# A change to a kernel

A Trainium2 kernel in raw Bass. Each change is traced through the code before it is run; then its result is given, and at the end why.

## The inputs

From the reference program:

~~~python
D_MODEL = 1024
BATCH = 1
SEQ = 2048
DEPTH = 1
CHUNK = 64
N_META = 16
HEAD_DIM = 64
N_Q_HEADS = 16
N_KV_HEADS = 2
Q_PER_KV = N_Q_HEADS // N_KV_HEADS
ATTN_WIDTH = N_Q_HEADS * HEAD_DIM
KV_WIDTH = N_KV_HEADS * HEAD_DIM
WINDOW = 128
WINDOW_CHUNKS = WINDOW // CHUNK
ROT_DIM = HEAD_DIM // 4
ROPE_THETA = 500000.0
POOL_WINDOWS = (2, 4, 8, 16)
N_POOL_GROUPS = len(POOL_WINDOWS)
POOL_WIDTH = D_MODEL
POOL_GROUP_DIM = POOL_WIDTH // N_POOL_GROUPS
MIX_WIDTH = ATTN_WIDTH + POOL_WIDTH
SPLIT_SIZES = (ATTN_WIDTH, KV_WIDTH, KV_WIDTH, ATTN_WIDTH, POOL_WIDTH, POOL_WIDTH)
IN_WIDTH = sum(SPLIT_SIZES)
SPLIT_POINTS = tuple(int(s) for s in np.cumsum(SPLIT_SIZES)[:-1])
EPS = 1e-6
NEG_INF = -1e30
kernel_name = "hymba_swa_sink_pool_hybrid"
_drawn_inputs = setup_inputs
def setup_inputs(seed: int = 0) -> dict:
    key = jax.random.key(seed)
    ks = jax.random.split(key, 9)
    f32 = jnp.float32
    x = jax.random.normal(ks[0], (BATCH, SEQ, D_MODEL), f32)
    meta_tokens = jax.random.normal(ks[1], (N_META, D_MODEL), f32)
    norm_gain = 1.0 + 0.02 * jax.random.normal(ks[2], (DEPTH, D_MODEL), f32)
    w_in = jax.random.normal(ks[3], (DEPTH, D_MODEL, IN_WIDTH), f32) * (D_MODEL ** -0.5)
    attn_sinks = jax.random.normal(ks[4], (DEPTH, N_Q_HEADS), f32)
    w_pool = jax.random.normal(ks[5], (DEPTH, N_POOL_GROUPS, POOL_GROUP_DIM, POOL_GROUP_DIM), f32) * (POOL_GROUP_DIM ** -0.5)
    pool_scale = 1.0 + 0.1 * jax.random.normal(ks[6], (DEPTH, POOL_WIDTH), f32)
    w_out = jax.random.normal(ks[7], (DEPTH, MIX_WIDTH, D_MODEL), f32) * (MIX_WIDTH ** -0.5)
    final_norm_gain = 1.0 + 0.02 * jax.random.normal(ks[8], (D_MODEL,), f32)
    return {"x": x, "meta_tokens": meta_tokens, "norm_gain": norm_gain, "w_in": w_in,
            "attn_sinks": attn_sinks, "w_pool": w_pool, "pool_scale": pool_scale,
            "w_out": w_out, "final_norm_gain": final_norm_gain}
def setup_inputs(seed=0):
    import zlib
    import numpy as np
    out = dict(_drawn_inputs(seed))
    spreads = {}
    factors = {'meta_tokens': 2.77, 'norm_gain': 5.472, 'attn_sinks': 8.0, 'final_norm_gain': 2.996}
    for name, (base, spread) in spreads.items():
        noise = np.random.default_rng([zlib.crc32(name.encode()), seed]).standard_normal(out[name].shape)
        drawn = base * np.exp(spread * noise) if base else spread * noise
        out[name] = jnp.asarray(drawn.astype(out[name].dtype))
    for name, factor in factors.items():
        out[name] = (out[name] * factor).astype(out[name].dtype)
    return out
~~~

## The kernel

This version passes the check below. Parts that the changes do not touch are left out, as marked.

~~~python
from contextlib import ExitStack
import numpy as np
import concourse.bass as bass
from concourse import mybir
F32 = mybir.dt.float32
F32R = mybir.dt.float32r
ACT = mybir.ActivationFunctionType
ALU = mybir.AluOpType
AXX = mybir.AxisListType.X
P = 128
D = 1024
KT = D // P
SEQ = 2048
META = 16
CH = 64
HD = 64
HALVES = 2
TOK = SEQ // HALVES
NTT = TOK // P
NCH = TOK // CH
TB = 512
NTB = TOK // TB
HT = 8
PT = 8
NG = 4
KEYS = META + 2 * CH
KPITCH = KEYS + META
# ... lines 28 to 31 left out
SCALE = HD ** -0.5
# ... lines 33 to 36 left out
PRODUCTS = 7
# ... lines 38 to 41 left out
TPG = NTT // TG
C_ADDS = PRODUCTS * TPG
# ... lines 44 to 55 left out
def build(nc, x, meta, wa, wu, wb, wp, wq, gain_n, gain_f, consts, ident_d, rot, rot_meta, out):
# ... lines 57 to 62 left out
    with ctx:
# ... lines 64 to 73 left out
        zh, zh_at = place("zh", [P, NTT, KT, P], F32R)
        zl, zl_at = place("zl", [P, NTT, KT, P], F32R)
        rows_in = [at(offset + 4 * TPG * D, name, [P, TPG, NTB, TB]) for name, offset in (("rows0", zh_at), ("rows1", zl_at))]
# ... lines 77 to 87 left out
        rows = [[rows_in[0][:, t, :, :] for t in range(TPG)], [gates[:, NTB * t:NTB * (t + 1), 0:TB] for t in range(TPG)]]
        gainf1 = gates[:, HT - NTB:HT, TB:2 * TB]
# ... lines 90 to 100 left out
        junk = at(pool_at + 12288, "junk", [P, D])
# ... lines 102 to 119 left out
        vtok, vtok_at = place("vtok", [P, NTT, P])
# ... lines 121 to 131 left out
        stat, _ = place("stat", [P, 72])
# ... lines 133 to 137 left out
        mprod, _ = place("mprod", [P, 2 * P])
        assert cursor[0] <= 229344, cursor[0]
        sinks, pscale = cst[:, 10:18], cst[:, 18:26]
        wh, wl = wsplit[:, :, 0, :], wsplit[:, :, 1, :]
        mx, negm, sarg, esink = (stat[:, 8 * i:8 * i + 8] for i in range(4))
        den, dsum, rden, pgate = (stat[:, 8 * i:8 * i + 8] for i in range(4, 8))
        f_ss, f_sd, f_rs = (stat[:, 8 * i:8 * i + 4] for i in range(3))
# ... lines 145 to 150 stand in the diff
        PTB, PTM = (SPARE, OB), PB[0]
        def sem(name):
            return ctx.enter_context(nc.semaphore(name))
        x_last, x_part = sem("x_last"), sem("x_part")
        ident_in = sem("ident_in")
        const_in = sem("const_in")
        meta_in = sem("meta_in")
        gn_first, gn_in = sem("gn_first"), sem("gn_in")
        gf_in = sem("gf_in")
# ... lines 160 to 164 left out
        out_last = sem("out_last")
# ... lines 166 to 180 left out
        o_done, o_gate = sem("o_done"), sem("o_gate")
        ks_in = sem("ks_in")
        vw_in = sem("vw_in")
        u_in, u_sum, u_pool, u_halo = (sem("u_" + n) for n in ("in", "sum", "pool", "halo"))
        gs_hi, gs_lo, gs_first = sem("gs_hi"), sem("gs_lo"), sem("gs_first")
        c_done, h_add, r_copy = sem("c_done"), sem("h_add"), sem("r_copy")
        t_in, t_step, wt_out = sem("t_in"), sem("t_step"), sem("wt_out")
# ... lines 188 to 193 stand in the diff
        cu_in = [sem(f"cu_in{i}") for i in range(4)]
        cp_in = [sem(f"cp_in{i}") for i in range(2)]
        cu_hi, cu_lo, cp_hi, cp_lo = sem("cu_hi"), sem("cu_lo"), sem("cp_hi"), sem("cp_lo")
        cm_done, cm_sb = sem("cm_done"), sem("cm_sb")
        wc_out = [sem(f"wc_out{i}") for i in range(2)]
        p_gate = sem("p_gate")
# ... lines 200 to 213 left out
        def quarter(z, tokens, rows):
            return z[:, 4 * tokens:4 * tokens + 4, 4 * rows:4 * rows + 4, :]
# ... lines 216 to 239 left out
        def queries(j, half):
            return qk[:, half * NCH // 2:(half + 1) * NCH // 2, 1 + j, :]
# ... lines 242 to 249 left out
        ANEW = [True, True, False, True, False, False, False]
        def c_bank(p, t):
            return ps[:, BANK[p] + t, :]
        def step_done(eng, h, s):
# ... lines 254 to 256 left out
            else:
                eng.wait_ge(c_done, C_ADDS * h + TPG * (p + 1))
# ... lines 259 to 288 left out
        def _(sp):
            def load(b, slot, src, size=1024, slot_first=False):
                if not slot_first:
                    sp.wait_ge(w_lo, b - 1)
                sp.dma_start(wraw[:, slot, 0:size], src).then_inc(w_in[slot], 16)
            def load_pool(g):
                if g >= 2:
                    sp.wait_ge(cp_lo, g - 1)
                sp.dma_start(cpraw[:, g % 2, :], wp[g]).then_inc(cp_in[g % 2], 16)
                for ct in range(2):
                    i = 2 * g + ct
                    if i >= 4:
                        sp.wait_ge(cu_lo, i - 3)
                    sp.dma_start(curaw[:, i % 4, :], wu[g, ct]).then_inc(cu_in[i % 4], 16)
            load_pool(0)
            load_pool(1)
            for t in range(2):
                sp.dma_start(xr[:, t, :], x[0, t]).then_inc(x_first[t], 16)
            sp.dma_start(gainn[:, :], gain_n).then_inc(gn_first, 16)
            load_pool(2)
            load_pool(3)
            for t in range(2, 4):
                sp.dma_start(xr[:, t, :], x[0, t]).then_inc(x_first[t], 16)
            load(0, 0, wa[0], slot_first=True)
            load(1, 1, wa[1], slot_first=True)
            for h in range(HALVES):
# ... lines 315 to 317 left out
                def gates_out(j):
                    sp.wait_ge(pb_free[0], FREES * h + j + 1 + CREDIT)
                    sp.wait_ge(pb_free[1], FREES * h + j + 1 + CREDIT)
                    sp.dma_start(gd[j], gstage[:, :]).then_inc(g_out, 16)
# ... lines 322 to 325 left out
                def gates_back(c):
                    cols = slice(4 * CH * c, 4 * CH * (c + 1))
                    sp.dma_start(gates[:, 0:HT - 1, cols], gd[:, :, cols].rearrange("j p t -> p j t")).then_inc(g_back, 16)
                for i in range(1, 1 + PAIR0):
# ... lines 330 to 333 left out
                    if i == 1:
                        sp.wait_ge(z_hi, NTT * (h + 1))
                        sp.wait_ge(z_lo, NTT * (h + 1))
                        for part, z in enumerate((zh, zl)):
                            sp.dma_start(za[part].rearrange("p t (k c) -> p t k c", c=P), quarter(z, 1, 0).bitcast(F32)).then_inc(za_out, 16)
                for b in range(NBLK):
                    sp.wait_ge(w_lo, block_s(h, b) - 1)
                    for half, (jj, prod) in enumerate(STREAM[2 * b:2 * b + 2]):
                        if prod > 3:
                            sums_out(sp, jj)
                        sp.dma_start(wraw[:, b % 2, half * TB:half * TB + TB], weight_of(PAIR0 + jj, prod)).then_inc(ws_in[b % 2], 16)
                    gates_behind(b)
                if h == 0:
                    composed(sp)
# ... lines 348 to 350 left out
                sp.wait_ge(g_out, 16 * (HT - 1) * (h + 1))
                sp.wait_ge(x_done, NPROD * h + place_of(HT - 1, 6) + 1)
                gates_back(0)
                sp.wait_ge(x_done, NPROD * h + place_of(HT - 1, 5) + 1)
                for part, z in enumerate((zh, zl)):
                    sp.dma_start(quarter(z, 1, 0).bitcast(F32), za[part].rearrange("p t (k c) -> p t k c", c=P)).then_inc(za_back, 16)
# ... lines 357 to 361 left out
                with sp.Fori(1, NG) as g:
                    for r in range(2):
                        load(block_b(h, g, r), r, wc[g, r])
                    for r in range(2):
                        load(block_b(h, g, 2 + r), r, wb[g, r])
                for p, (_, w_src) in enumerate(FACTORS):
                    if h == 0 and p == 2:
                        sp.wait_ge(wt_out, 16 * 2 * KT)
# ... lines 370 to 383 stand in the diff
            gp = nc.gpsimd
            gp.memset(warm[:, :].bitcast(F32), 0.0).then_inc(zero_r, 1)
            gp.dma_start(ident[:, :], ident_d).then_inc(ident_in, 16)
            gp.dma_start(cst[:, :], consts).then_inc(const_in, 16)
            gp.dma_start(rotm[:, :, :], rot_meta).then_inc(const_in, 16)
            gp.dma_start(meta_rows[:, :], meta).then_inc(meta_in, 16)
            gp.memset(kw[:, :], 0.0).then_inc(s_done, CREDIT)
            gp.memset(vw[:, 0, :], 0.0).then_inc(o_gate, CREDIT)
            gp.memset(vw[:, 1, :], 0.0).then_inc(o_done, CREDIT)
            def load_tables(h):
                gp.dma_start(cos_t[:, :], rot[h, 0]).then_inc(rot_tab, 16)
                gp.dma_start(sin_t[:, :], rot[h, 1]).then_inc(rot_tab, 16)
            def store_row(h, tg, t):
                pool.wait_ge(f_out, NTT * h + TPG * tg + t + 1)
                gp.dma_start(out[h, TPG * (1 - tg) + t].rearrange("p (b n) -> p b n", n=TB), rows[tg][t]).then_inc(out_done[tg], 16)
            def store_product(g):
                pool.wait_ge(cm_sb, 2 * g + 2)
                for dt in range(2):
                    gp.dma_start(wc[g, dt], cout[:, g % 2, dt, :]).then_inc(wc_out[g % 2], 16)
            def load_rows(h, t):
                pool.wait_ge(z_t, NTT * h + t - 4 + 1)
                gp.dma_start(xr[:, t - 4, :], x[h, t]).then_inc(x_in[t - 4], 16)
            FIRST, EARLY = 4, 2
            def weights_in(i):
# ... lines 408 to 410 left out
                for tile in range(2):
                    gp.dma_start(qk[:, NCH // 2 * tile:NCH // 2 * (tile + 1), slot, :],
                                 chunks(wa[2 + 2 * (PAIR0 + i // 2) + tile])[:, i % 2:NCH:2, :]).then_inc(ta_in[slot], 16)
            def weights_sum(i):
# ... lines 415 to 417 left out
                for k, (o, a, b) in enumerate(((b11, b12, b11), (b12, b22, b12), (b22, b22, b11), (b21, b21, b22))):
                    gp.tensor_tensor(o, a, b, ALU.subtract).then_inc(ta_step, 1)
                    pool.wait_ge(ta_step, 4 * i + k + 1)
                gp.dma_start(chunks(wat[i // 2].rearrange("p q n -> p (q n)"))[:, i % 2:2 * NCH:2, :], qk[:, :, slot, :]).then_inc(ta_out[slot], 16)
# ... lines 422 to 424 left out
            for h in range(HALVES):
# ... lines 426 to 432 left out
                else:
                    for t in range(4, NTT):
# ... lines 435 to 445 left out
                def times_cos(r):
                    settle(pool)
                    pool.wait_ge(rot_sw, r + 1)
                    gp.tensor_tensor(rotsrc[:, :], rotsrc[:, :], cos_t[:, :], ALU.mult).then_inc(rot_cos, 1)
                times_cos((1 + HT) * h)
                if h == 0:
                    pool.wait_ge(km_sw, 1)
                    gp.tensor_tensor(km[:, :], km[:, :], rotm[:, 0, :], ALU.mult).then_inc(km_chain, 1)
                    gp.tensor_tensor(kms[:, :], kms[:, :], rotm[:, 1, :], ALU.mult).then_inc(km_chain, 1)
                    pool.wait_ge(km_chain, 2)
                    gp.tensor_tensor(km[:, :], km[:, :], kms[:, :], ALU.add).then_inc(km_chain, 1)
# ... lines 457 to 459 left out
                    for end in (slice(0, META), slice(KPITCH - META, KPITCH)):
                        gp.tensor_copy(kw[:, end], km[:, :]).then_inc(km_done, 1)
                    pool.wait_ge(m_ev, 2)
                    for kv in range(2):
                        last = gp.tensor_tensor(vmm[:, META * kv:META * kv + META], vm[:, :], cst[:, kv:kv + 1].to_broadcast([P, META]), ALU.mult)
                    last.then_inc(vmm_r, 1)
# ... lines 466 to 468 left out
                def window_keys(pair, slot):
                    settle(pool)
                    pool.wait_ge(s_done, NCH * h + 2 * pair + slot + CREDIT)
                    gp.tensor_copy(kw[:, META + CH * slot:META + CH * slot + CH], qk[:, 2 * pair + slot, 0, :]).then_inc(ks_in, 1)
# ... lines 473 to 477 left out
                def quarters_in(i):
                    if i > 0:
                        pool.wait_ge(wt_out, 16 * i)
                    cols = slice(i % 4 * TB // 2, (i % 4 + 1) * TB // 2)
                    gp.dma_start(tq[:, :, :], wq[:, i // 4, :, cols].rearrange("q p n -> p q n")).then_inc(t_in, 16)
                def quarters_sum(i):
                    b11, b12, b21, b22 = (tq[:, q, :] for q in range(4))
                    pool.wait_ge(t_in, 16 * (i + 1))
                    for k, (o, a, b) in enumerate(((b11, b12, b11), (b12, b22, b12), (b22, b22, b11), (b21, b21, b22))):
                        gp.tensor_tensor(o, a, b, ALU.subtract).then_inc(t_step, 1)
                        pool.wait_ge(t_step, 4 * i + k + 1)
                    cols = slice(i % 4 * TB // 2, (i % 4 + 1) * TB // 2)
                    gp.dma_start(wt[:, i // 4, :, cols].rearrange("q p n -> p q n"), tq[:, :, :]).then_inc(wt_out, 16)
                pool.wait_ge(rot_done, (1 + HT) * (h + 1))
                gp.memset(ubuf[:, 0:PRE - META], 0.0).then_inc(u_halo, 1)
# ... lines 493 to 508 left out
                gp.tensor_tensor(gsl_first[:, :], gates[:, 0, 0:TB], gsh[:, 0, :].bitcast(F32), ALU.subtract).then_inc(gs_first, 1)
# ... lines 510 to 512 left out
                gp.dma_start(gainf[:, :], gain_f).then_inc(gf_in, 16)
                if h + 1 < HALVES:
                    gp.dma_start(gainn[:, :], gain_n).then_inc(gn_in, 16)
                    pool.wait_ge(p_gate, PT * (h + 1))
                    load_tables(h + 1)
                for tg in (1, 0):
                    for t in range(TPG):
                        gp.dma_start(rows_in[tg][:, t, :, :], x[h, TPG * (1 - tg) + t].rearrange("p (b n) -> p b n", n=TB)).then_inc(res_in[tg], 16)
                if h + 1 < HALVES:
                    pool.wait_ge(c_used, C_MID * h + 1)
                    pool.wait_ge(wt_out, 16 * 2 * KT)
                    for t in range(TPG):
# ... lines 525 to 530 stand in the diff
                pool.wait_ge(out_done[tg], 16 * TPG * (HALVES - tg))
        @block.scalar
        def _(act):
            sc = nc.scalar
            def split_hi(h, pos, slot, size=1024, after_a=False):
                if isinstance(pos, tuple):
                    b = block_c(h, *pos)
# ... lines 538 to 542 left out
                sc.activation(wh[:, slot, 0:size], wraw[:, slot, 0:size], ACT.Copy).then_inc(w_hi, 1)
            def square(src, junk, acc):
                return sc.activation(junk, src, ACT.Square, scale=1.0 / 32.0, accum_out=acc)
            def z_head(h, t):
# ... lines 547 to 550 left out
                square(xr[:, t % 4, :], junk[:, :], ssq[:, t % 4:t % 4 + 1]).then_inc(z_ssq, 1)
                act.wait_ge(z_ssq, NTT * h + t + 1)
                sc.activation(std[:, t % 4:t % 4 + 1], ssq[:, t % 4:t % 4 + 1], ACT.Sqrt, bias=epst).then_inc(z_std, 1)
            def z_tail(h, t):
                act.wait_ge(z_t, NTT * h + t + 1)
                sc.activation(zh[:, t, :, :].rearrange("p k t -> p (k t)"),
                              ps[:, z_bank(h, t):z_bank(h, t) + 2, :].rearrange("p b n -> p (b n)"), ACT.Copy).then_inc(z_hi, 1)
            def final_stats(h, t, spill=junk[:, :].rearrange("p (b n) -> p b n", n=TB)):
                k = NTT * h + t
                tg, i = divmod(t, TPG)
                act.wait_ge(h_add, C_ADDS * h + TPG * (5 + tg) + i + 1)
                src, bias = rows[tg][i], epst
                if tg > 0:
                    act.wait_ge(f_bias, h + 1)
                    src, spill, bias = src[:, 1, :], spill[:, 1, :], f_b1[:, i:i + 1]
                square(src, spill, f_ss[:, t % 4:t % 4 + 1]).then_inc(f_ssq, 1)
                act.wait_ge(f_ssq, k + 1)
                sc.activation(f_sd[:, t % 4:t % 4 + 1], f_ss[:, t % 4:t % 4 + 1], ACT.Sqrt, bias=bias).then_inc(f_std, 1)
            def copy_meta(count):
                act.wait_ge(m_prod, count + 1)
                sc.activation(mprod[0:2 * META, :], ps[0:2 * META, SPARE, 0:2 * P], ACT.Copy).then_inc(m_sb, 1)
            def turned_hi(g):
                for ct in range(2):
# ... lines 574 to 577 left out
                    sc.activation(cuh[:, i % 4, :], curaw[:, i % 4, :], ACT.Copy).then_inc(cu_hi, 1)
            def copy_product(g, parts=range(2)):
                if g >= 2:
                    act.wait_ge(wc_out[g % 2], 16 * 2 * (g // 2))
                for part in parts:
                    act.wait_ge(cm_done, 2 * g + part + 1)
                    sc.activation(cout[:, g % 2, :, part * TB:part * TB + TB].rearrange("p d (k c) -> p k d c", c=P),
                                  ps[:, 2 * part:2 * part + 2, :].rearrange("p b (j d c) -> p (b j) d c", d=2, c=P),
                                  ACT.Copy).then_inc(cm_sb, 1)
            for h in range(HALVES):
                if h == 0:
                    act.wait_ge(eps_r, 1)
                    sc.activation(f_sd[:, 3:4], epst, ACT.Sqrt)
# ... lines 591 to 613 left out
                def to_rotary(h, a, r):
                    for tb in range(NTB):
# ... lines 616 to 618 left out
                        i = sc.activation(rotsrc[:, tb * TB:tb * TB + TB], ps[:, PB[tb], :], ACT.Copy)
# ... lines 620 to 694 left out
                for q, (jj, prod) in enumerate(STREAM):
                    j = PAIR0 + jj
                    if prod in (7, 1, 6):
# ... lines 698 to 700 left out
                        there = z_keep(j) if prod == 7 else queries(j, 0 if prod == 1 else 1)
# ... lines 702 to 704 left out
                    if prod in (5, 3):
# ... lines 706 to 715 left out
                        src = gate_tile_at(h, j)[:, tb * TB:tb * TB + TB] if prod == 5 or j + 1 == HT else s_bank(j, prod)
                        sc.activation(wsum[:, tb * TB:tb * TB + TB], src, ACT.Tanh, scale=0.5).then_inc(tanh_r, 1)
# ... lines 718 to 722 left out
                def exponents(n):
                    act.wait_ge(s_negm, n + 1)
                    for kv in range(2):
                        for u in range(4):
                            i = sc.activation(probs[:, u, kv * KEYS:kv * KEYS + KEYS], score_tile(u, kv), ACT.Exp,
                                              bias=negm[:, 4 * kv + u:4 * kv + u + 1], scale=SCALE,
                                              accum_out=den[:, 4 * kv + u:4 * kv + u + 1])
                            if kv == 0 and u == 1:
                                act.wait_ge(s_sarg, n + 1)
                                sc.activation(esink, sarg, ACT.Exp)
# ... lines 733 to 736 left out
                def attend_group(g, last):
                    for sub in range(4):
                        n = NCH * h + 4 * g + sub
                        def copy_out(tb):
                            if sub < 2:
# ... lines 742 to 744 left out
                                sc.activation(ubuf[:, PRE + tb * TB:PRE + tb * TB + TB], ps[:, PB[tb], :], ACT.Copy).then_inc(u_in, 1)
# ... lines 746 to 755 left out
                        sc.activation(vw[lo_p:hi_p, :, :], vtok[lo_p:hi_p, 2 * g + sub // 2, :].rearrange("p (k d) -> p k d", k=2),
                                      ACT.Copy).then_inc(vw_in, 1)
                        if last and sub == 3:
                            act.wait_ge(o_gate, NCH * h + NCH // TG + CREDIT)
                            for k in range(2):
                                sc.activation(gsh[:, k, :], gate_half[0][:, k, :], ACT.Copy).then_inc(gs_hi, 1)
                        act.wait_ge(t_done, n + 1)
                        for kv in range(2):
                            sc.activation(pt[:, kv, :], ps[:, PTB[kv], :], ACT.Copy).then_inc(pt_hi, 1)
                        for u in range(4):
                            i = sc.activation(ptm[0:32, u * P:u * P + P], ps[32 * u:32 * u + 32, PTM, 0:P], ACT.Copy)
                        i.then_inc(pt_hi, 1)
                        act.wait_ge(pt_hi, 4 * n + 3)
                        sc.activation(ptm[64:96, :], ptm[0:32, :].bitcast(F32), ACT.Copy).then_inc(pt_hi, 1)
                        copy_out(1)
                        if not (last and sub == 3):
# ... lines 772 to 776 left out
                def gated_hi(s):
# ... lines 778 to 782 left out
                    sc.activation(gsh[:, s % 4, :], FACTORS[p][0][:, k, :], ACT.Copy).then_inc(gs_hi, 1)
# ... lines 784 to 788 left out
                for s in range(C_STEPS):
# ... lines 790 to 792 left out
                    elif s % 2 == 0 and h + 1 < HALVES:
# ... lines 794 to 797 left out
                    if p == 4 and k % 2 == 1:
                        t = k // 2
                        act.wait_ge(h_add, C_ADDS * h + TPG + t + 1)
                        act.wait_ge(sum4, KT * h + NTB * t + 1)
                        act.wait_ge(gs_lo, (C_STEPS - 1) * h + 2 * KT + NTB * t)
                        sc.activation(rows[1][t][:, 0, :], rows_in[1][:, t, 0, :], ACT.Copy).then_inc(r_copy, 1)
                        square(rows_in[1][:, t, 0, :], junk[:, 0:TB], f_s1[:, t:t + 1]).then_inc(f_early, 1)
                        act.wait_ge(f_early, TPG * h + t + 1)
                    if p == 5 and k < 4 and h + 1 < HALVES:
# ... lines 807 to 814 stand in the diff
            def split_lo(b, slot, size=1024):
                dve.wait_ge(w_hi, b + 1)
                ve.tensor_tensor(wl[:, slot, 0:size], wraw[:, slot, 0:size], wh[:, slot, 0:size].bitcast(F32), ALU.subtract).then_inc(w_lo, 1)
            def hold():
                ve.memset(small[:, 13:14], 0.0)
            for tb in range(NTB):
                ve.memset(small[:, 14 + tb:15 + tb], 0.0).then_inc(pb_free[tb], CREDIT)
            ve.memset(epst, EPS).then_inc(eps_r, 1)
            def z_head(h, t):
                i = t % 4
                dve.wait_ge(z_std, NTT * h + t + 1)
                ve.reciprocal(rstd[:, i:i + 1], std[:, i:i + 1]).then_inc(z_rstd, 1)
                dve.wait_ge(z_rstd, NTT * h + t + 1)
                ve.scalar_tensor_tensor(xr[:, i, :], xr[:, i, :], rstd[:, i:i + 1], gainn[:, :], ALU.mult, ALU.mult).then_inc(z_norm, 1)
            def z_tail(h, t):
                dve.wait_ge(z_hi, NTT * h + t + 1)
# ... lines 831 to 833 left out
            def final_rows(h, t, parts=(slice(0, NTB),)):
                k = NTT * h + t
                i = t % 4
                dve.wait_ge(f_std, k + 1)
                ve.reciprocal(f_rs[:, i:i + 1], f_sd[:, i:i + 1]).then_inc(f_rstd, 1)
                dve.wait_ge(f_rstd, k + 1)
                row = rows[t // TPG][t % TPG]
                gain = (gainf[:, :].rearrange("p (b n) -> p b n", n=TB), gainf1)[t // TPG]
                if t == TPG:
                    dve.wait_ge(gf_in, 32 * (h + 1))
                for part in parts:
                    ve.scalar_tensor_tensor(row[:, part, :], row[:, part, :], f_rs[:, i:i + 1], gain[:, part, :], ALU.mult, ALU.mult).then_inc(f_out, 1)
# ... lines 846 to 875 left out
            for h in range(HALVES):
# ... lines 877 to 880 left out
                def swap(r):
# ... lines 882 to 885 left out
                    ve.tensor_tensor(swapped[:, :], swapped[:, :], sin_t[:, :], ALU.mult).then_inc(rot_sin, 1)
                def times_cos(r):
                    dve.wait_ge(rot_sw, r + 1)
                    ve.tensor_tensor(rotsrc[:, :], rotsrc[:, :], cos_t[:, :], ALU.mult).then_inc(rot_cos, 1)
                def rotate(r, dst):
# ... lines 891 to 893 left out
                    ve.tensor_tensor(dst, rotsrc[:, :].rearrange("p (c t) -> p c t", t=CH),
                                     swapped[:, :].rearrange("p (c t) -> p c t", t=CH), ALU.add).then_inc(rot_done, 1)
                def meta_sum(dst, count):
                    dve.wait_ge(m_done, count + 1)
                    ve.tensor_reduce(dst, ps[:, SPARE, 2 * P:2 * P + 2 * META].rearrange("p (l t) -> p t l", l=2), AXX, ALU.add).then_inc(m_ev, 1)
                def silu(dst, use, count, tb):
                    dve.wait_ge(tanh_r, count)
                    ve.scalar_tensor_tensor(dst, wsum[:, tb * TB:tb * TB + TB], 1.0, ps[:, PB[tb], :], ALU.add, ALU.mult).then_inc(pb_free[tb], 1)
# ... lines 902 to 988 left out
                for q, (jj, prod) in enumerate(STREAM):
                    j = PAIR0 + jj
                    r = (1 + HT) * h + 1 + j
                    if prod in (2, 4):
                        half = prod // 4
# ... lines 994 to 1040 left out
                def attend_group(g, last):
                    for sub in range(4):
# ... lines 1043 to 1061 left out
                        for half in range(2):
                            heads = slice(4 * half, 4 * half + 4)
                            dve.wait_ge(s_exp, 2 * n + half + 1)
                            ve.tensor_tensor(dsum[:, heads], den[:, heads], esink[:, heads], ALU.add).then_inc(d_sum, 1)
                            dve.wait_ge(d_sum, 2 * n + half + 1)
                            ve.reciprocal(rden[:, heads], dsum[:, heads]).then_inc(d_rcp, 1)
                            dve.wait_ge(d_rcp, 2 * n + half + 1)
                            pr, at_meta = probs[:, :, half * KPITCH:half * KPITCH + 2 * CH], META0 + META * half
                            ve.tensor_tensor(pmeta[:, :, half, :], probs[:, :, at_meta:at_meta + META],
                                             rden[:, heads].unsqueeze(2).to_broadcast([P, 4, META]), ALU.mult)
                            ve.tensor_tensor(pr, pr, rden[:, heads].unsqueeze(2).to_broadcast([P, 4, 2 * CH]), ALU.mult).then_inc(p_ready, 1)
# ... lines 1073 to 1085 left out
                        if not (last and sub == 3):
                            maxima(n + 1)
                        gate_tile(1)
                        if last and sub == 3:
# ... lines 1090 to 1096 left out
                        ve.scalar_tensor_tensor(gslice, ps[:, OB, :].rearrange("p (j t) -> p j t", t=CH), 0.5, gslice, ALU.mult, ALU.mult).then_inc(o_gate, 1)
                        if sub >= 2:
# ... lines 1099 to 1101 left out
                            ve.scalar_tensor_tensor(gates[:, HT + i, :], pooled[:, sub - 2, :], stat[:, bass.ds(56 + i, 1)],
                                                    gates[:, HT + i, :], ALU.mult, ALU.mult).then_inc(p_gate, 1)
# ... lines 1104 to 1111 left out
                def add_rows(p, t):
                    dve.wait_ge(c_done, C_ADDS * h + TPG * p + t + 1)
                    for tg, dh in GOES[p]:
                        there = rows_in[tg][:, t, dh, :]
                        ve.tensor_tensor(rows[1][t][:, 1, :] if p == 6 else there, c_bank(p, t), there, ALU.add).then_inc(h_add, 1)
                gated_lo(2)
                for s in range(C_STEPS):
                    b = s // 2 + 1
                    if s % 2 == 0 and (b < C_BLOCKS or h + 1 < HALVES):
# ... lines 1121 to 1124 left out
                    if p == 0:
# ... lines 1126 to 1129 left out
                        ve.tensor_tensor(asum[:, k, :], gate_half[2][:, k, :], gate_half[3][:, k, :], ALU.add).then_inc(sum1, 1)
# ... lines 1131 to 1146 left out
                    if p == 5 and k < 4 and h + 1 < HALVES:
                        if k == 0:
                            dve.wait_ge(gn_in, 16 * (h + 1))
                        z_head(h + 1, k)
                    if p == 6 and k == 2:
                        dve.wait_ge(f_early, TPG * (h + 1))
                        dve.wait_ge(r_copy, TPG * (h + 1))
                        ve.tensor_tensor(f_b1, f_s1, epst.to_broadcast([P, TPG]), ALU.add).then_inc(f_bias, 1)
                    if p == 6 and 2 <= k < 2 + TPG:
# ... lines 1156 to 1166 stand in the diff
            def rhs_z(z, tb, k):
                return z[:, tb * (TB // P):(tb + 1) * (TB // P), k, :]
            def project_k0():
                pe.wait_ge(w_hi, block_a(h, 0) + 1)
                for pair in range(2):
                    cols = slice(2 * P * pair, 2 * P * (pair + 1))
                    pe.wait_ge(z_hi, NTT * h + 2 * pair + 2)
                    for k in range(KT):
                        te.matmul(ps[:, 0, cols], wh[:, 0, k * P:k * P + P], zh[:, 2 * pair:2 * pair + 2, k, :], start=pair == 0 and k == 0, stop=False)
                pe.wait_ge(w_lo, block_a(h, 0) + 1)
                for k in range(KT):
                    te.matmul(ps[:, 0, :], wl[:, 0, k * P:k * P + P], rhs_z(zh, 0, k), start=False, stop=False)
                pe.wait_ge(z_lo, NTT * h + 4)
                for k in range(KT):
                    last = te.matmul(ps[:, 0, :], wh[:, 0, k * P:k * P + P], rhs_z(zl, 0, k), start=False, stop=k == KT - 1)
                last.then_inc(pb_done[0], 1)
            def project(slot, tb, k0, k1, bank=None):
                bank = tb if bank is None else bank
                for k in range(k0, k1):
                    w_h, w_l = wh[:, slot, k * P:k * P + P], wl[:, slot, k * P:k * P + P]
                    te.matmul(ps[:, PB[bank], :], w_h, rhs_z(zh, tb, k), start=k == 0, stop=False)
                    te.matmul(ps[:, PB[bank], :], w_h, rhs_z(zl, tb, k), start=False, stop=False)
                    last = te.matmul(ps[:, PB[bank], :], w_l, rhs_z(zh, tb, k), start=False, stop=k == KT - 1)
                if k1 == KT:
                    last.then_inc(pb_done[bank], 1)
                return last
            def project_meta(slot):
                for k in range(KT):
                    last = te.matmul(ps[0:2 * META, SPARE, 0:2 * P], zm[:, k, :, :].rearrange("p l t -> p (l t)"),
                                     wsplit[:, slot, :, k * P:k * P + P], start=k == 0, stop=k == KT - 1)
                last.then_inc(m_prod, 1)
            def turn_meta(count):
                pe.wait_ge(m_sb, count + 1)
                for l in range(2):
                    last = te.matmul(ps[:, SPARE, 2 * P:2 * P + 2 * META], mprod[0:2 * META, l * P:l * P + P],
                                     ident[0:2 * META, 0:2 * META], start=l == 0, stop=l == 1)
                last.then_inc(m_done, 1)
            def z_transpose(h, t):
                pe.wait_ge(z_norm, NTT * h + t + 1)
# ... lines 1206 to 1209 left out
                elif t > 3:
                    pe.wait_ge(z_lo, NTT * h + t - 2)
                    if h == 0:
                        pe.wait_ge(cm_sb, 2 * NG)
                    elif t < 6:
                        pe.wait_ge(z_lo, NTT * h + t - 1)
                elif t == 3:
                    pe.wait_ge(z_lo, NTT * h + 1)
                elif h > 0:
                    pe.wait_ge(h_add, C_ADDS * h - (TPG if t < 2 else 0))
                for k in range(KT):
                    last = te.transpose(ps[:, z_bank(h, t) + k // 4, (k % 4) * P:(k % 4) * P + P], xr[:, t % 4, k * P:k * P + P], ident[:, :])
                last.then_inc(z_t, 1)
            pe.wait_ge(zero_r, 1)
            with pe.Fori(0, WARM // 4):
                for _ in range(4):
                    te.matmul(ps[:, SPARE, 0:KPITCH], warm[:, 0:P], warm[:, :], start=True, stop=True)
            pe.wait_ge(ident_in, 16)
            def product(g):
                pe.wait_ge(cp_lo, g + 1)
                for part in range(2):
                    if g > 0:
                        pe.wait_ge(cm_sb, 2 * (g - 1) + part + 1)
                    for ct in range(2):
                        i = 2 * g + ct
                        if part == 0:
                            pe.wait_ge(cu_lo, i + 1)
                        m_h, m_l = (w[:, g % 2, ct * 2 * P:(ct + 1) * 2 * P] for w in (cph, cpl))
                        for k in range(4 * part, 4 * part + 4):
                            u_h, u_l = (w[:, i % 4, k * P:k * P + P] for w in (cuh, cul))
                            po = ps[:, k // 2, k % 2 * 2 * P:(k % 2 + 1) * 2 * P]
                            te.matmul(po, u_h, m_h, start=ct == 0 and k % 2 == 0, stop=False)
                            te.matmul(po, u_h, m_l, start=False, stop=False)
                            last = te.matmul(po, u_l, m_h, start=False, stop=ct == 1 and k % 2 == 1)
                    last.then_inc(cm_done, 1)
            for h in range(HALVES):
# ... lines 1246 to 1274 left out
                if h == 0:
                    pe.wait_ge(zm_step, 4)
                    for k in range(KT):
                        last = te.transpose(ps[:, SPARE, k * META:k * META + META], meta_rows[:, k * P:k * P + P], ident[0:META, 0:META])
# ... lines 1279 to 1298 left out
                for m in range(NTT):
                    last = te.transpose(ps[:, m // 4, (m % 4) * P:(m % 4) * P + P], wsum[:, m * P:m * P + P], ident[:, :])
# ... lines 1301 to 1319 left out
                for q, (jj, prod) in enumerate(STREAM):
# ... lines 1321 to 1338 left out
                    for k in range(4):
                        at_w = (q % 2 * 4 + k) * P
                        w_h, w_l = wh[:, q // 2 % 2, at_w:at_w + P], wl[:, q // 2 % 2, at_w:at_w + P]
                        te.matmul(bank, w_h, z_h[:, :, k, :], start=anew and k == 0, stop=False, skip_group_check=True)
                        te.matmul(bank, w_h, z_l[:, :, k, :], start=False, stop=False, skip_group_check=True)
                        last = te.matmul(bank, w_l, z_h[:, :, k, :], start=False, stop=k == 3, skip_group_check=True)
                    last.then_inc(x_done, 1)
# ... lines 1346 to 1348 left out
                def scores(n, c):
                    pe.wait_ge(ks_in, n + 1)
                    for u in range(4):
                        for kv in range(2):
                            rows_kv = slice(kv * HD, kv * HD + HD)
                            window = slice(META * (1 - kv), META * (1 - kv) + KEYS)
                            last = te.matmul(score_tile(u, kv), qk[rows_kv, c, 1 + 2 * u:3 + 2 * u, :].rearrange("p j t -> p (j t)"),
                                             kw[rows_kv, window], start=True, stop=True)
                    last.then_inc(s_done, 1)
                for tb in range(NTB):
                    pe.wait_ge(pb_free[tb], FREES * h + HT - 1 + CREDIT)
                def attend_group(g, last_group):
                    for sub in range(4):
# ... lines 1362 to 1391 left out
                        def transposes(kv):
                            for u in range(4):
                                last = te.transpose(ps[:, PTB[kv], u * P:u * P + P], probs[:, u, kv * KPITCH:kv * KPITCH + 2 * CH], ident[:, :])
                            return last
# ... lines 1396 to 1402 left out
                        te.transpose(ps[:, PTM, 0:P], pmeta[:, :, :, :].rearrange("p u k t -> p (u k t)"), ident[:, :])
# ... lines 1404 to 1411 left out
                        pe.wait_ge(vw_in, n + 1)
                        ob = ps[:, OB, :]
                        for kv in range(2):
                            te.matmul(ps[kv * HD:kv * HD + HD, OB, :], vw[:, kv, :], pt[:, kv, :], start=True, stop=False)
                        if very_last:
                            project(slot, 1, KT - 1, KT)
                        pe.wait_ge(pt_lo, n + 1)
# ... lines 1419 to 1427 stand in the diff
                    else:
                        pe.wait_ge(gs_lo, (C_STEPS - 1) * h + s)
                    for t in ts:
                        if k == 0 and p == 1 and t == 0:
                            pe.wait_ge(o_gate, NCH * (h + 1) + CREDIT)
                        elif k == 0 and p == 1 and t == PB[0] - BANK[1]:
                            for tb in range(NTB):
                                pe.wait_ge(pb_free[tb], FREES * (h + 1) + CREDIT)
                        elif k == 0 and p > 1:
                            pe.wait_ge(h_add, C_ADDS * h + TPG * (p - 2) + t + 1)
# ... lines 1438 to 1446 stand in the diff
                        last.then_inc(c_used, 1)
# ... lines 1448 to 1457 stand in the diff
    inv = (np.float32(500000.0) ** (-np.arange(half, dtype=np.float32) * np.float32(2.0 / (HD // 4)))).astype(np.float32)
    ang = np.arange(META + SEQ, dtype=np.float32)[None, :] * inv[:, None]
    cos, sin = np.cos(ang).astype(np.float32), np.sin(ang).astype(np.float32)
    c = np.ones((HD, META + SEQ), np.float32)
    s = np.zeros((HD, META + SEQ), np.float32)
    c[0:half], c[half:2 * half] = cos, cos
    s[0:half], s[half:2 * half] = -sin, sin
    return np.concatenate([c, c]), np.concatenate([s, s])
def kernel(x, meta_tokens, norm_gain, w_in, attn_sinks, w_pool, pool_scale, w_out, final_norm_gain):
# ... lines 1467 to 1473 left out
    def tiles(cols):
        t = w[:, np.stack(cols)]
        return np.ascontiguousarray(t.reshape(KT, P, len(cols), P).transpose(2, 1, 0, 3).reshape(len(cols), P, KT * P))
    cols = [np.arange(k0, k0 + P), np.arange(v0, v0 + P)]
    for j in range(HT):
        cols += [q0 + pairs[j], g0 + pairs[j]]
    wa = tiles(cols)
    cols = []
    for g in range(NG):
        cols += [np.arange(p0 + (2 * g + i) * P, p0 + (2 * g + i + 1) * P) for i in range(2)]
    wb = tiles(cols).reshape(NG, 2, P, KT * P)
    wu = np.ascontiguousarray(w[:, u0:p0].T.reshape(NG, 2, P, D))
    wp = np.ascontiguousarray(np.asarray(w_pool)[0].reshape(NG, 2, P, 2 * P).transpose(0, 2, 1, 3).reshape(NG, P, 4 * P))
    rows = np.concatenate(pairs + [HT * P + np.arange(PT * P)])
    wq = np.asarray(w_out)[0][rows].reshape(2, KT // 2, 2, P, 2, TB).transpose(0, 4, 1, 3, 2, 5).reshape(4, KT // 2, P, 2 * TB)
# ... lines 1489 to 1500 left out
    rot = np.stack([np.stack([t[:, META + h * TOK:META + (h + 1) * TOK] for t in (cos, sin)]) for h in range(HALVES)])
    rot_meta = np.stack([cos[:, :META], sin[:, :META]], axis=1)
    arrays = {
        "x": np.asarray(x)[0].reshape(HALVES, NTT, P, D),
# ... lines 1505 to 1516 left out
    out = nc.dram_tensor("out_y", (HALVES, NTT, P, D), F32, kind="ExternalOutput").ap()
# ... lines 1518 to 1520 left out
~~~

## The check

Each version is built for the chip and then run in the instruction-level simulator with its race detector on. The run must end, and the outputs must be finite and agree with the reference within bounds. A version can fail by a data race, a semaphore race, a deadlock, NaN or inf, wrong values, a read of memory that it has not written, or a refusal by the build. The simulator fills memory that was never written with NaN and refuses most reads of bytes that still belong to an earlier tile.

## Change 1, to the kernel above

~~~diff
--- before.py
+++ after.py
@@ -145,6 +145,7 @@
         ssq, std, rstd = small[:, 0:4], small[:, 4:8], small[:, 8:12]
         epst = small[:, 12:13]
         f_s1, f_b1 = stat[:, 4:8], stat[:, 12:16]
+        f_p1 = stat[:, 24:25]
         nsinks = stat[:, 64:72]
         ps = ctx.enter_context(nc.psum_tensor("ps", [P, 8, TB], F32))
         OB, SPARE, PB = 4, 5, (6, 7)
@@ -188,6 +189,7 @@
         sum1, sum2, sum3, sum4 = (sem(f"sum{i}") for i in range(1, 5))
         f_ssq, f_std, f_rstd, f_out = sem("f_ssq"), sem("f_std"), sem("f_rstd"), sem("f_out")
         f_early, f_bias = sem("f_early"), sem("f_bias")
+        f_part, f_gain, f_last = sem("f_part"), sem("f_gain"), sem("f_last")
         zero_r = sem("zero_r")
         eps_r = sem("eps_r")
         psc_r = sem("psc_r")
@@ -370,14 +372,16 @@
                     for i in range(KT // 2):
                         load(block_c(h, KT // 2 * p + i), i % 2, w_src[i])
             for t in range(TPG):
-                sp.wait_ge(f_out, NTT * (HALVES - 1) + TPG + t + 1)
+                if t + 1 < TPG:
+                    sp.wait_ge(f_out, NTT * (HALVES - 1) + TPG + t + 1)
                 there = out[HALVES - 1, t].rearrange("p (b n) -> p b n", n=TB)
                 if t + 1 < TPG:
                     sp.dma_start(there, rows[1][t]).then_inc(out_last, 16)
                 else:
+                    sp.wait_ge(f_out, NTT * HALVES)
+                    sp.dma_start(there[:, 1, :], rows[1][t][:, 1, :]).then_inc(out_last, 16)
+                    sp.wait_ge(f_last, 1)
                     sp.dma_start(there[:, 0, :], rows[1][t][:, 0, :]).then_inc(out_last, 16)
-                    sp.wait_ge(f_out, NTT * HALVES + 1)
-                    sp.dma_start(there[:, 1, :], rows[1][t][:, 1, :]).then_inc(out_last, 16)
             sp.wait_ge(out_last, 16 * (TPG + 1))
         @block.gpsimd
         def _(pool):
@@ -525,6 +529,10 @@
                         gp.dma_start(xr[:, t, :], x[h + 1, t]).then_inc(x_in[t], 16)
                 pool.wait_ge(gs_lo, (C_STEPS - 1) * h + 4 * KT - 1)
                 gp.dma_start(gainf1, gain_f.rearrange("p (b n) -> p b n", n=TB)).then_inc(gf_in, 16)
+                if h + 1 == HALVES:
+                    pool.wait_ge(f_bias, HALVES)
+                    pool.wait_ge(gf_in, 32 * HALVES)
+                    gp.tensor_tensor(rows[1][TPG - 1][:, 0, :], rows[1][TPG - 1][:, 0, :], gainf1[:, 0, :], ALU.mult).then_inc(f_gain, 1)
                 for t in range(TPG):
                     store_row(h, 0, t)
             for tg in range(TG):
@@ -807,8 +815,21 @@
                         z_head(h + 1, k)
                     if p == 6 and 1 <= k < 1 + TPG:
                         final_stats(h, k - 1)
-            for t in range(TPG, NTT):
+            for t in range(TPG, NTT - 1):
                 final_stats(HALVES - 1, t)
+            src, spill = rows[1][TPG - 1][:, 1, :], junk[:, TB:2 * TB]
+            act.wait_ge(h_add, C_ADDS * HALVES)
+            sc.activation(spill[:, 0:TB // 2], src[:, 0:TB // 2], ACT.Square, scale=1.0 / 32.0, accum_out=f_p1).then_inc(f_ssq, 1)
+            act.wait_ge(f_ssq, NTT * HALVES)
+            sc.activation(f_p1, f_p1, ACT.Identity, bias=f_b1[:, 3:4]).then_inc(f_part, 1)
+            act.wait_ge(h_add, C_ADDS * HALVES + 1)
+            sc.activation(spill[:, TB // 2:TB], src[:, TB // 2:TB], ACT.Square, scale=1.0 / 32.0, accum_out=f_ss[:, 3:4]).then_inc(f_ssq, 1)
+            act.wait_ge(f_part, 1)
+            act.wait_ge(f_ssq, NTT * HALVES + 1)
+            sc.activation(f_sd[:, 3:4], f_ss[:, 3:4], ACT.Sqrt, bias=f_p1).then_inc(f_std, 1)
+            act.wait_ge(f_gain, 1)
+            act.wait_ge(f_rstd, NTT * HALVES)
+            sc.activation(rows[1][TPG - 1][:, 0, :], rows[1][TPG - 1][:, 0, :], ACT.Copy, scale=f_rs[:, 3:4]).then_inc(f_last, 1)
         @block.vector
         def _(dve):
             ve = nc.vector
@@ -1156,11 +1177,21 @@
                         if k == 2:
                             dve.wait_ge(gf_in, 32 * h + 16)
                         final_rows(h, k - 2)
-                for t in range(TPG):
+                for t in range(TPG if h + 1 < HALVES else TPG - 1):
                     add_rows(PRODUCTS - 1, t)
                     if h + 1 == HALVES and t > 0:
                         final_rows(h, TPG + t - 1)
-            final_rows(HALVES - 1, NTT - 1, parts=(0, 1))
+            t = TPG - 1
+            dve.wait_ge(c_done, C_ADDS * HALVES)
+            ve.tensor_tensor(rows[1][t][:, 1, :], c_bank(PRODUCTS - 1, t), rows_in[1][:, t, 1, :], ALU.add).then_inc(h_add, 1)
+            dve.wait_ge(c_done, C_ADDS * HALVES + 1)
+            dve.wait_ge(h_add, C_ADDS * HALVES)
+            ve.tensor_tensor(rows[1][t][:, 1, TB // 2:TB], c_bank(PRODUCTS - 2, t)[:, TB // 2:TB], rows[1][t][:, 1, TB // 2:TB], ALU.add).then_inc(h_add, 1)
+            final_rows(HALVES - 1, NTT - 2)
+            dve.wait_ge(f_std, NTT * HALVES)
+            ve.reciprocal(f_rs[:, 3:4], f_sd[:, 3:4]).then_inc(f_rstd, 1)
+            dve.wait_ge(f_rstd, NTT * HALVES)
+            ve.scalar_tensor_tensor(rows[1][t][:, 1, :], rows[1][t][:, 1, :], f_rs[:, 3:4], gainf1[:, 1, :], ALU.mult, ALU.mult).then_inc(f_out, 1)
         @block.tensor
         def _(pe):
             te = nc.tensor
@@ -1419,9 +1450,9 @@
                         te.matmul(ob, vmeta[0:96, :], ptm[0:96, :], start=False, stop=True).then_inc(o_done, 1)
                 for g in range(NG):
                     attend_group(g, g == NG - 1)
-                def step(s, ts=range(TPG)):
+                def step(s, ts=range(TPG), c0=0, c1=TB, into=None, fresh=False):
                     p, k = divmod(s, KT)
-                    slot, half = s // 2 % 2, slice(s % 2 * TB, s % 2 * TB + TB)
+                    slot, half = s // 2 % 2, slice(s % 2 * TB + c0, s % 2 * TB + c1)
                     pe.wait_ge(w_lo, block_c(h, s // 2) + 1)
                     if s == 0:
                         pe.wait_ge(gs_first, h + 1)
@@ -1438,9 +1469,10 @@
                         low = gsl_first if s == 0 else gsl[:, s % 4, :]
                         g_h, g_l = gsh[:, s % 4, t * P:t * P + P], low[:, t * P:t * P + P]
                         w_h, w_l = wh[:, slot, half], wl[:, slot, half]
-                        te.matmul(c_bank(p, t), g_h, w_h, start=ANEW[p] and k == 0, stop=False, skip_group_check=True)
-                        te.matmul(c_bank(p, t), g_h, w_l, start=False, stop=False, skip_group_check=True)
-                        last = te.matmul(c_bank(p, t), g_l, w_h, start=False, stop=k == KT - 1, skip_group_check=True)
+                        po = (c_bank(p, t) if into is None else into)[:, c0:c1]
+                        te.matmul(po, g_h, w_h, start=ANEW[p] and k == 0 or fresh, stop=False, skip_group_check=True)
+                        te.matmul(po, g_h, w_l, start=False, stop=False, skip_group_check=True)
+                        last = te.matmul(po, g_l, w_h, start=False, stop=k == KT - 1, skip_group_check=True)
                         if k == KT - 1:
                             last.then_inc(c_done, 1)
                     if k < KT - 1:
@@ -1448,10 +1480,16 @@
                 for s in range(C_STEPS - 4):
                     step(s)
                 S = C_STEPS
-                last_steps = [((S - 4, S - 3), (0, 1)), ((S - 2, S - 1), (0,)), ((S - 2, S - 1), (1,)), (range(S - 4, S), (2,)), (range(S - 4, S), (3,))]
+                last_steps = [((S - 4, S - 3), (0, 1)), ((S - 2, S - 1), (0,)), ((S - 2, S - 1), (1,)), (range(S - 4, S), (2,))]
                 for steps, ts in [(range(S - 4, S), range(TPG))] if h + 1 < HALVES else last_steps:
                     for s in steps:
                         step(s, ts)
+                if h + 1 == HALVES:
+                    for s in range(S - 4, S):
+                        step(s, (TPG - 1,), 0, TB // 2)
+                    pe.wait_ge(h_add, C_ADDS * h + TPG * (PRODUCTS - 1))
+                    for s in range(S - 4, S):
+                        step(s, (TPG - 1,), TB // 2, TB, into=c_bank(PRODUCTS - 2, TPG - 1), fresh=s == S - 4)
 _INS = ["x", "meta", "wa", "wu", "wb", "wp", "wq", "gain_n", "gain_f", "consts", "ident", "rot", "rot_meta"]
 def rotary_tables():
     half = HD // 4 // 2
~~~

### Trace

1. Hunks in order.
   - `f_p1 = stat[:, 24:25]`; new semaphores `f_part`, `f_gain`, `f_last`.
   - SP tail: the last row's column half 1 is sent after `f_out` 16, half 0 after `f_last` 1.
   - GpSimd: at h=1, multiplies `rows[1][3][:, 0, :]` by `gainf1[:, 0, :]`.
   - ScalarE tail: row 7's statistics in two quarter-row squares, then a scaled Copy of half 0.
   - VectorE tail: add of row 7 in two parts (`h_add`, PSUM banks of products 6 and 5), custom reciprocal and scaling.
   - TensorE: `step` gains a column range, a target bank and `fresh`; tile 3's last four steps run as left columns, then right columns into product 5's bank.

2. Constants. NTT = 1024/128 = 8. `rows` has two groups, so TPG = 4 and C_ADDS = 28. KT = 8 and C_STEPS = 7*8 = 56, in line with seven products. The BANK and GOES lines are left out. `ANEW`, the wait `TPG * (p - 2)` and `PB[0] - BANK[1]` being a tile index in 0..3 point to two four-bank groups used alternately: even products in one, odd in the other.

3. TensorE columns. Steps S-8..S-5 (k=0..3) of product 6 run with all four tiles over 512 columns. Then t=0,1, t=2 finish. For t=3, steps S-4..S-1 write columns 0:256 of product 6's bank. Weight slice: `s % 2 * TB + c0` to `+ c1`, giving 0:256 or 512:768, then 256:512 or 768:1024. These are the matching columns. The right columns k=4..7 go into `c_bank(5, 3)[:, 256:512]`. Sum: the bank of 6 on the right holds the earlier products plus k=0..3, and the other bank holds k=4..7. Every k is counted once.

4. Are the written bits right? `fresh=s == S - 4` gives `start` on the first matmul only; it clears the bank's bits and overwrites 256:512. The next two have start False and add. Steps S-3..S-1 have fresh False and add. In product 6's bank, start is False and the bits stay set. Clearing bank 5's left columns' bits harms nobody, because nothing later reads or accumulates there.

5. Is bank 5's old content still needed? PE waits for `h_add` >= 28 + 24 = 52. `final_stats` uses `TPG * (5 + tg) + i + 1`, so product 5's adds are numbers 21..24 of a half. All four are done at 52, `add_rows(5, 3)` included. VectorE reaches 52 before its final rows of product 6, as `final_stats(h, 3)` already needs it at k=4. The wait is satisfiable and closes the overwrite.

6. Could VectorE and TensorE meet in one bank? `c_done` in h=1: 28+24 after product 5, 55 after tiles 0..2 of product 6, 56 after the left part, 57 after the right. VectorE reads product 6's bank at 56, when PE writes only product 5's bank. It reads that one at 57, when PE has finished. The right half of the first bank ended at S-5, earlier in PE order; the Trainium skill's PSUM page says matmuls complete in program order and that a synchronised read of a partial sum is allowed. The stop flag is not set for those columns. `skip_group_check=True` is on every matmul of the group, so the open group is not a clear ground for refusal, though the check's internals are unseen.

7. Repeated steps add `c_used` increments (k=4..6) at the end of h=1. Both old and new code repeat these steps; the new extra ones come after every first visit. The four slots `s % 4` and two weight slots hold S-4..S-1, and nothing is loaded after them in h=1. No printed wait can be met early by increments this late.

8. VectorE run. Loop t=0,1,2: adds 53, 54, 55; final rows 4 and 5. Then `c_done` 56, add to 56; `c_done` 57 and own `h_add` 56, add of 256:512 to 57. The own wait closes the read-after-write. Operands: one PSUM input, one SBUF input, legal. Then `final_rows(1, 6)` waits `f_std` 15; ScalarE's `final_stats(1, 6)` needs `h_add` 55, already given. No cycle.

9. ScalarE run. `f_ssq` is 15 after row 6. Wait 56, square of 0:256 makes 16; wait 16; Identity writes `f_p1 + f_b1[3]`, `f_part` 1. Wait 57, square of 256:512 makes 17; waits for `f_part` 1 and `f_ssq` 17; Sqrt makes `f_std` 16. Value: left half plus eps in `f_b1`, plus both quarters, each scaled by (1/32)^2. This is the mean of 1024 squares plus eps. The first square touches 0:256 while VectorE writes 256:512: disjoint.

10. Does `stat` column 24 collide? It is `esink` column 0, last read by VectorE in `dsum` of the last chunk. Column 24 is next written after `h_add` 56, later on VectorE's FIFO, and `d_sum` was waited. `f_ss` is 0:4, `f_s1` 4:8, `f_sd` 8:12, `f_b1` 12:16, `f_rs` 16:20, so 24 is free. `f_sd[3]` was read by the reciprocal of row 3 before `h_add` 57; ordered.

11. Junk 512:1024 was last written by row 6's square, waited through `f_ssq` 15. Closed.

12. GpSimd multiply. `f_bias` 2 comes after VectorE waited for `r_copy` 8, so ScalarE's copy into `rows[1][3][:, 0, :]` has landed. `gf_in` 64 is the total of four DMAs. `rows[1][3]` is `gates[:, 6:8, 0:512]`, `gainf1` is `gates[:, 6:8, 512:1024]`; shapes are [128, 512] in both. Does anybody else read half 0 meanwhile? The early square reads `rows_in[1]`, and the final squares of group 1 read half 1 only. VectorE's rows 4..6 lie in gates 0:6. Both operands are in SBUF, legal for GpSimd. The stores queued behind it wait on `f_out` 9..12, and VectorE does not wait for them in h=1.

13. End of row 7. VectorE's reciprocal makes `f_rstd` 16 (15 from rows before). It scales half 1 after `f_std` 16, which follows both squares; `gf_in` 64 was waited in `final_rows(1, 4)`. `f_out` goes 15 to 16. ScalarE waits for `f_gain` 1 and `f_rstd` 16, then copies half 0 with scale `f_rs[:, 3:4]`. A per-partition scale is an ordinary ScalarE operand, and Copy without bias needs nothing else. Half 0 gets gain then rstd, the same product.

14. SP: waits 13, 14, 15, then 16, then `f_last` 1; five DMAs of 16 meet `out_last` 80. Replacing the old `f_out` 17 leaves no waiter on 17 in the printed lines.

15. Weighing. No count is short and no access is left open. The riskiest new access is the overwrite of product 5's bank 3rd tile with `fresh`, closed by `pe.wait_ge(h_add, C_ADDS * h + TPG * (PRODUCTS - 1))`. What remains is the left-out BANK and GOES lines, the open group, and the builder's view of the scaled Copy. The forecast is a pass.

Verdict before the run: it passes the check (chance of passing: 85 in 100).

### Result

The version passed the check.

## Why change 1 passed

A near version failed with a data race:

~~~text
PsumBankConflict: PSUM bank conflict (core 0): DVE READ(ps) and the earlier PE WRITE(ps) both use PSUM bank 3, partitions 0-31, and nothing orders them: the earlier instruction is PE instruction #5629 and engine DVE is only synchronized with PE instructions through #5617.
Prior Instruction I-11807 :  PE Matmult out=[dt.float32@ps_set+1792:[[4096, 128], [1, 256]]] in=[dt.float32r@wsplit_70_set+2816:[[4096, 128], [1, 256]], dt.float32r@gsl_54_set+1920:[[2048, 128], [1, 128]]] start_tensor_calc=False stop_tensor_calc=True tile_size=(128, 128) tile_position=(0, 0)  update:S[c_done]++1
[cut]
~~~

From that version to this one:

~~~diff
--- before.py
+++ after.py
@@ -1183,8 +1183,9 @@
                         final_rows(h, TPG + t - 1)
             t = TPG - 1
-            for part in range(2):
-                cols = slice(part * TB // 2, (part + 1) * TB // 2)
-                dve.wait_ge(c_done, C_ADDS * (HALVES - 1) + TPG * (PRODUCTS - 1) + t + part + 1)
-                ve.tensor_tensor(rows[1][t][:, 1, cols], c_bank(PRODUCTS - 1, t)[:, cols], rows_in[1][:, t, 1, cols], ALU.add).then_inc(h_add, 1)
+            dve.wait_ge(c_done, C_ADDS * HALVES)
+            ve.tensor_tensor(rows[1][t][:, 1, :], c_bank(PRODUCTS - 1, t), rows_in[1][:, t, 1, :], ALU.add).then_inc(h_add, 1)
+            dve.wait_ge(c_done, C_ADDS * HALVES + 1)
+            dve.wait_ge(h_add, C_ADDS * HALVES)
+            ve.tensor_tensor(rows[1][t][:, 1, TB // 2:TB], c_bank(PRODUCTS - 2, t)[:, TB // 2:TB], rows[1][t][:, 1, TB // 2:TB], ALU.add).then_inc(h_add, 1)
             final_rows(HALVES - 1, NTT - 2)
             dve.wait_ge(f_std, NTT * HALVES)
@@ -1450,5 +1451,5 @@
                 for g in range(NG):
                     attend_group(g, g == NG - 1)
-                def step(s, ts=range(TPG), c0=0, c1=TB):
+                def step(s, ts=range(TPG), c0=0, c1=TB, into=None, fresh=False):
                     p, k = divmod(s, KT)
                     slot, half = s // 2 % 2, slice(s % 2 * TB + c0, s % 2 * TB + c1)
@@ -1469,7 +1470,8 @@
                         g_h, g_l = gsh[:, s % 4, t * P:t * P + P], low[:, t * P:t * P + P]
                         w_h, w_l = wh[:, slot, half], wl[:, slot, half]
-                        te.matmul(c_bank(p, t)[:, c0:c1], g_h, w_h, start=ANEW[p] and k == 0, stop=False, skip_group_check=True)
-                        te.matmul(c_bank(p, t)[:, c0:c1], g_h, w_l, start=False, stop=False, skip_group_check=True)
-                        last = te.matmul(c_bank(p, t)[:, c0:c1], g_l, w_h, start=False, stop=k == KT - 1, skip_group_check=True)
+                        po = (c_bank(p, t) if into is None else into)[:, c0:c1]
+                        te.matmul(po, g_h, w_h, start=ANEW[p] and k == 0 or fresh, stop=False, skip_group_check=True)
+                        te.matmul(po, g_h, w_l, start=False, stop=False, skip_group_check=True)
+                        last = te.matmul(po, g_l, w_h, start=False, stop=k == KT - 1, skip_group_check=True)
                         if k == KT - 1:
                             last.then_inc(c_done, 1)
@@ -1484,7 +1486,9 @@
                         step(s, ts)
                 if h + 1 == HALVES:
-                    for c0 in (0, TB // 2):
-                        for s in range(S - 4, S):
-                            step(s, (TPG - 1,), c0, c0 + TB // 2)
+                    for s in range(S - 4, S):
+                        step(s, (TPG - 1,), 0, TB // 2)
+                    pe.wait_ge(h_add, C_ADDS * h + TPG * (PRODUCTS - 1))
+                    for s in range(S - 4, S):
+                        step(s, (TPG - 1,), TB // 2, TB, into=c_bank(PRODUCTS - 2, TPG - 1), fresh=s == S - 4)
 _INS = ["x", "meta", "wa", "wu", "wb", "wp", "wq", "gain_n", "gain_f", "consts", "ident", "rot", "rot_meta"]
 def rotary_tables():
~~~

The easiest place to break was VectorE's early read of tile 3's product 6 bank. In the near version the first `ve.tensor_tensor` read columns 0:256 of `c_bank(PRODUCTS - 1, t)` at `c_done` 56, while PE wrote columns 256:512 of that same bank. The message names the write: `ps_set+1792` is 3*512 + 256, so bank 3, right columns. PE #5629 is 12 past #5617, which equals four steps of three matmuls, the whole right part. Disjoint columns do not help. By the PSUM skill page, two engines on one bank and quadrant at once collide, and the message applies that rule.

Here the right part goes to `into=c_bank(PRODUCTS - 2, TPG - 1)`, so after 56 PE no longer writes bank 3. VectorE reads the other bank only after `c_done` 57. PE overwrites that bank only after `pe.wait_ge(h_add, C_ADDS * h + TPG * (PRODUCTS - 1))`, 28 + 24 = 52, when product 5's last add has read it. `fresh=s == S - 4` then starts the sum anew, so k=0..3 in bank 3 and k=4..7 in the other bank are each added once. `dve.wait_ge(h_add, C_ADDS * HALVES)` orders the second add after the first. Removing any of these lines is not run.

The trace in hindsight. The forecast was right. Step 6 decided it, with steps 4 and 5 for the reused bank: at `c_done` 56 PE is writing another bank, and at 57 it has finished. Recounted: `h_add` 52, then 56 and 57; `f_ssq` 15, 16, 17; `f_std` 16; `out_last` 80.

Step 2 inferred the bank layout with the `BANK` lines left out; the near message gives bank 3 for product 6, tile 3, and the pass, with the race detector on, shows no conflict with product 5's bank. The pass also settles step 15's other doubts: the open group with `skip_group_check=True` and the scaled `ACT.Copy` were accepted. It settles nothing about a run on the chip.

To carry over. When a matmul output is split by columns so that another engine can read one part while PE still writes the rest, with nothing to order the two, check that the remaining writes go to a different PSUM bank (or at least a different quadrant), and that the borrowed bank's last reader is waited for before its first overwrite.
